# A change to a kernel

A Trainium2 kernel in Tile. Each change is traced through the code before it is run; then its result is given, and at the end why.

## The inputs

From the reference program:

~~~python
D_MODEL = 1024
BATCH = 1
SEQ = 512
DEPTH = 2
MIX_A = D_MODEL // 2
RET_HEADS = 4
RET_HEAD_DIM = (D_MODEL - MIX_A) // RET_HEADS
RET_WIDTH = RET_HEADS * RET_HEAD_DIM
IN_COLS = 2 * MIX_A + 4 * RET_WIDTH
CONV_WIDTH = 31
RET_CHUNK = 128
ROPE_BASE = 10000.0
S5_GROUP = 16
S5_GROUPS = D_MODEL // S5_GROUP
S5_STATE = 64
D_FF = 4 * D_MODEL
N_EVEN = (DEPTH + 1) // 2
N_ODD = DEPTH // 2
EPS = 1e-6
kernel_name = "hybrid_conv_retention_s5_adaln_encoder"
_drawn_inputs = setup_inputs
def setup_inputs(seed: int = 0) -> dict:
    key = jax.random.key(seed)
    ks = jax.random.split(key, 32)
    f32 = jnp.float32
    def nrm(k, shape, scale):
        return jax.random.normal(k, shape, f32) * scale
    P, G, Cg = S5_STATE, S5_GROUPS, S5_GROUP
    return {
        "x": nrm(ks[0], (BATCH, SEQ, D_MODEL), 1.0),
        "c": nrm(ks[1], (BATCH, D_MODEL), 1.0),
        "norm_g": 1.0 + nrm(ks[2], (DEPTH, 2, D_MODEL), 0.05),
        "ada_w": nrm(ks[3], (DEPTH, D_MODEL, 6 * D_MODEL), 0.5 * D_MODEL ** -0.5),
        "ada_b": nrm(ks[4], (DEPTH, 6 * D_MODEL), 0.02),
        "w_in": nrm(ks[5], (N_EVEN, D_MODEL, IN_COLS), D_MODEL ** -0.5),
        "conv_w": nrm(ks[6], (N_EVEN, CONV_WIDTH, MIX_A), CONV_WIDTH ** -0.5),
        "conv_b": nrm(ks[7], (N_EVEN, MIX_A), 0.02),
        "cln_g": 1.0 + nrm(ks[8], (N_EVEN, MIX_A), 0.05),
        "cln_b": nrm(ks[9], (N_EVEN, MIX_A), 0.02),
        "w_out": nrm(ks[10], (N_EVEN, MIX_A + RET_WIDTH, D_MODEL), (MIX_A + RET_WIDTH) ** -0.5),
        "s5_lam_re": -0.5 + nrm(ks[11], (N_ODD, 2, G, P), 0.01),
        "s5_lam_im": math.pi * jnp.arange(P, dtype=f32) + nrm(ks[12], (N_ODD, 2, G, P), 0.01),
        "s5_log_step": jax.random.uniform(ks[13], (N_ODD, 2, G), f32,
                                          math.log(1e-3), math.log(1e-1)),
        "s5_b_re": nrm(ks[14], (N_ODD, 2, G, P, Cg), (2 * Cg) ** -0.5),
        "s5_b_im": nrm(ks[15], (N_ODD, 2, G, P, Cg), (2 * Cg) ** -0.5),
        "s5_c_re": nrm(ks[16], (N_ODD, 2, G, Cg, P), 0.5),
        "s5_c_im": nrm(ks[17], (N_ODD, 2, G, Cg, P), 0.5),
        "s5_d": nrm(ks[18], (N_ODD, D_MODEL), 1.0),
        "w_glu_a": nrm(ks[19], (N_ODD, D_MODEL, D_MODEL), D_MODEL ** -0.5),
        "w_glu_b": nrm(ks[20], (N_ODD, D_MODEL, D_MODEL), D_MODEL ** -0.5),
        "w_fc1": nrm(ks[21], (DEPTH, D_MODEL, D_FF), D_MODEL ** -0.5),
        "w_fc2": nrm(ks[22], (DEPTH, D_FF, D_MODEL), D_FF ** -0.5),
        "norm_f": 1.0 + nrm(ks[23], (D_MODEL,), 0.05),
    }
def setup_inputs(seed=0):
    import zlib
    import numpy as np
    out = dict(_drawn_inputs(seed))
    spreads = {}
    factors = {'conv_b': 8.0,
     'cln_g': 7.474,
     'cln_b': 27.933,
     's5_lam_re': 200.0,
     's5_lam_im': 27.128,
     's5_log_step': 37.392,
     's5_b_re': 37.008,
     's5_b_im': 36.624,
     's5_c_re': 35.352,
     's5_c_im': 36.2}
    for name, (base, spread) in spreads.items():
        noise = np.random.default_rng([zlib.crc32(name.encode()), seed]).standard_normal(out[name].shape)
        drawn = base * np.exp(spread * noise) if base else spread * noise
        out[name] = jnp.asarray(drawn.astype(out[name].dtype))
    for name, factor in factors.items():
        out[name] = (out[name] * factor).astype(out[name].dtype)
    return out
~~~

## The kernel

This version passes the check below. Parts that the changes do not touch are left out, as marked.

~~~python
import math
import numpy as np
import concourse.bacc as bacc
import concourse.bass as bass
import concourse.tile as tile
from concourse import mybir
from contextlib import ExitStack
from concourse.bass_utils import run_bass_kernel_spmd as _run
F32 = mybir.dt.float32
F32R = mybir.dt.float32r
I32 = mybir.dt.int32
AF = mybir.ActivationFunctionType
ALU = mybir.AluOpType
MUL, ADD, SUB = ALU.mult, ALU.add, ALU.subtract
P = 128
S = 512
D = 1024
NT = D // P
FF = 4096
HEADS = 4
TAPS = 31
G = 64
L = 8
NK = S // L
EPS = 1e-6
def _units(w):
    k, m = w.shape
    v = w.reshape(k // 1024, 8, P, m // P, P)
    return np.ascontiguousarray(v.transpose(3, 0, 2, 1, 4)).reshape(m // P, k // 1024, P, 1024)
def _consts():
    half = 64
    inv = 10000.0 ** (-np.arange(0, P, 2, dtype=np.float64) / P)
    ang = np.arange(S, dtype=np.float64)[None, :] * inv[:, None]
    rope = np.empty((P, 2, S), np.float32)
    rope[:half, 0] = rope[half:, 0] = np.cos(ang)
    rope[:half, 1] = -np.sin(ang)
    rope[half:, 1] = np.sin(ang)
    gam = 1.0 - 2.0 ** (-5.0 - np.arange(HEADS, dtype=np.float64))
    dist = np.abs(np.arange(896)[None, :] - 384 - np.arange(P)[:, None]).astype(np.float64)
    dec = gam[None, :, None] ** dist[:, None, :] * P ** -0.5
    diag = np.zeros((16, G, 16), np.float32)
    diag[np.arange(16), :, np.arange(16)] = 1.0
# ... lines 43 to 51 left out
def _layout(i):
# ... lines 53 to 66 left out
    o["cvw"] = cw.reshape(P, 4 * TAPS)
    o["cvp"] = np.concatenate([f[n][0].reshape(4, P).T for n in ("conv_b", "cln_g", "cln_b")], axis=1)
    o["w_out"] = _units(f["w_out"][0])
    o["w_ga"] = _units(f["w_glu_a"][0])
    o["w_gb"] = _units(f["w_glu_b"][0])
# ... lines 72 to 74 left out
    for n in ("lam_re", "lam_im"):
        o[n] = f["s5_" + n][0].transpose(0, 2, 1).reshape(P, G)
    o["lstep"] = np.repeat(f["s5_log_step"][0][:, None, :], 64, axis=1).reshape(P, G)
    bc = [f["s5_" + n][0].transpose(0, 3, 1, 2) for n in ("c_re", "c_im")]
    bc += [f["s5_" + n][0].transpose(0, 2, 1, 3) for n in ("b_re", "b_im")]
    o["bc"] = np.stack(bc, axis=2).reshape(P, 4, 8, 128).transpose(2, 0, 1, 3)
    bt = np.stack([f["s5_" + n][0].transpose(3, 1, 0, 2).reshape(16, 16, 512) for n in ("b_re", "b_im")], axis=2)
    o["bt"] = np.repeat(bt.transpose(1, 0, 2, 3), 8, axis=1)
    o["dsk"] = np.broadcast_to(f["s5_d"][0].reshape(1, D), (16, D))
    o.update(_consts())
    return {k: np.ascontiguousarray(v) for k, v in o.items()}
def _fit(fn, lo, hi, deg):
    x = np.cos(np.pi * (np.arange(400) + 0.5) / 400) * (hi - lo) / 2 + (hi + lo) / 2
    return np.polynomial.Chebyshev.fit(x, fn(x), deg, domain=[lo, hi]).convert(
        kind=np.polynomial.Polynomial).coef
class Kern:
    def __init__(self, tc, a):
        self.tc, self.nc, self.a = tc, tc.nc, a
        self.bg = []
        self.debt = 0.0
        self.pin = False
        self.stack = ExitStack()
    def step(self, us):
        self.debt += us
        while self.debt > 0 and self.bg:
            try:
                c = next(self.bg[0])
                self.debt -= c
                self.spent = getattr(self, 'spent', 0) + c
            except StopIteration:
                self.bg.pop(0)
        if not self.bg:
            self.debt = 0.0
    def drain(self, until=None):
        while self.bg and (until is None or until in self.bg):
            self.step(1.0)
    def psum(self):
        return self.pp.tile([P, 512], F32, name="ps", tag="ps")
    def work(self, shape=(P, 512), dt=F32):
        return self.wk.tile(list(shape), dt, name="wk", tag="wk")
    def mm(self, out, lhsT, rhs, start=True, stop=True, **kw):
        i = self.nc.tensor.matmul(out, lhsT=lhsT, rhs=rhs, start=start, stop=stop, **kw)
        if self.pin:
            self.tc.keep_in_program_order(i)
        return i
    def load(self, out, src):
        self.tc.keep_in_program_order(self.nc.sync.dma_start(out, src))
    def load_unit(self, src):
        raw = self.raw.tile([P, 1024], F32, name="raw", tag="raw")
        self.load(raw, src)
        return raw
    def split_unit(self, raw):
        nc = self.nc
        hi = self.wh.tile([P, 1024], F32R, name="wh", tag="wh")
        lo = self.wl.tile([P, 1024], F32R, name="wl", tag="wl")
        nc.scalar.copy(hi, raw)
        nc.vector.tensor_tensor(lo, raw, hi.bitcast(F32), SUB)
        return hi, lo
    def unit(self, src):
        return self.split_unit(self.load_unit(src))
    def mm3(self, ps, w, k, x, first, last):
        hi, lo = w[0][:, k * P:(k + 1) * P], w[1][:, k * P:(k + 1) * P]
        self.mm(ps, hi, x[0], first, False)
        self.mm(ps, hi, x[1], False, False)
        self.mm(ps, lo, x[0], False, last)
    def gemm(self, srcs, xs, done, group=1, korder=range(8), pace=0.0):
        srcs = list(srcs)
        gs = group if isinstance(group, (list, tuple)) else [group]
        m = gi = 0
        while m < len(srcs):
            g = gs[min(gi, len(gs) - 1)]
            gi += 1
            part = srcs[m:m + g]
            ws = [self.unit(s) for s in part]
            pss = [self.psum() for _ in part]
            ks = list(korder)
            for n, k in enumerate(ks):
                for w, ps in zip(ws, pss):
                    self.mm3(ps, w, k, xs[k], n == 0, n == len(ks) - 1)
            for j, ps in enumerate(pss):
                done(m + j, ps)
                self.step(pace)
            m += len(part)
    def split(self, src, dst=None, tag=("hh", "hl")):
        nc = self.nc
        hi = self.hp.tile([P, 512], F32R, name=tag[0], tag=tag[0])
        lo = self.hp.tile([P, 512], F32R, name=tag[1], tag=tag[1])
        nc.scalar.copy(hi, src)
        nc.vector.tensor_tensor(lo, src, hi.bitcast(F32), SUB)
        return hi, lo
    def col_sums(self, ps, col, tiles):
        for b in range(4):
            for n, t in enumerate(tiles):
                self.mm(ps[:, col + b:col + b + 1], t[:, b * P:(b + 1) * P], self.one,
                        n == 0, n == len(tiles) - 1)
    def rsqrt(self, ps, n, scale):
        nc = self.nc
        v = self.sm.tile([P, 16], F32, name="rv", tag="rv")[:, :n]
        r = self.sm.tile([P, 16], F32, name="rr", tag="rr")[:, :n]
        t = self.sm.tile([P, 16], F32, name="rt", tag="rt")[:, :n]
        nc.vector.tensor_scalar(v, ps[:, :n], scale, EPS, MUL, ADD)
        nc.scalar.activation(t, v, AF.Sqrt)
        nc.vector.reciprocal(r, t)
        nc.vector.tensor_tensor(t, r, r, MUL)
        nc.vector.tensor_tensor(t, t, v, MUL)
        nc.vector.tensor_scalar(t, t, -0.5, 1.5, MUL, ADD)
        nc.vector.tensor_tensor(r, r, t, MUL)
        return r
    def bcast(self, ps, v):
        for b in range(4):
            self.mm(ps[:, b * P:(b + 1) * P], v[:, b:b + 1].broadcast_to([P, P]), self.ident)
    def add_sq(self, i, t):
        nc = self.nc
        if i == 0:
            self.ssq = self.acc.tile([P, 512], F32, name="ssq", tag="ssq")
            nc.scalar.activation(self.ssq, t, AF.Square)
        else:
            sq = self.work()
            nc.scalar.activation(sq, t, AF.Square)
            nc.vector.tensor_tensor(self.ssq, self.ssq, sq, ADD)
    def rstd(self):
        ps = self.psum()
        self.col_sums(ps, 0, [self.ssq])
        r = self.rsqrt(ps, 4, 1.0 / D)
        pb = self.psum()
        self.bcast(pb, r)
        return pb
    def norm_tile(self, i, pb, gs, sh, f32=False):
        nc = self.nc
        t = self.work()
        nc.vector.scalar_tensor_tensor(t, self.x[i], gs[:, i:i + 1], pb, MUL, MUL)
        if f32:
            h = self.work()
            nc.scalar.activation(h, t, AF.Identity, bias=sh[:, i:i + 1])
            return h
        hi = self.hp.tile([P, 512], F32R, name="hh", tag="hh")
        lo = self.hp.tile([P, 512], F32R, name="hl", tag="hl")
        nc.scalar.activation(hi, t, AF.Identity, bias=sh[:, i:i + 1])
        nc.vector.scalar_tensor_tensor(lo, t, sh[:, i:i + 1], hi.bitcast(F32), ADD, SUB)
        return hi, lo
    def ada_load(self, l, n):
        return [self.load_unit(self.a["adn"][l, n, h]) for h in range(2)]
    def ada_mm(self, blocks):
        ps = self.psum()
        for i, (l, n, raws) in enumerate(blocks):
            for h in range(2):
                for g in range(4):
                    self.mm(ps[32 * g:32 * g + 32, i * 256:(i + 1) * 256],
                            self.cT[:, 4 * h + g:4 * h + g + 1].broadcast_to([P, 32]),
                            raws[h][:, g * 256:(g + 1) * 256], h == 0, h == 1, tile_position=(0, 32 * g))
        w = 256 * len(blocks)
        row = self.sm.tile([P, 512], F32, name="adr", tag="adr")
        self.nc.scalar.copy(row[:, 0:w], ps[:, 0:w])
        for j in range(2 * len(blocks)):
            self.mm(ps[:, j:j + 1], row[:, j * P:(j + 1) * P], self.sel)
        return ps
    def ada_end(self, blocks, ps):
        nc = self.nc
        for i, (l, n, _) in enumerate(blocks):
            q = l * 48 + 2 * n
            nc.vector.tensor_tensor(self.mod[:, q:q + 2], ps[:, 2 * i:2 * i + 2], self.adab[:, q:q + 2], ADD)
            w, c = n // 4, 2 * (n % 4)
            if w in (1, 4):
                c += (2 * l + (w == 4)) * NT
                nc.vector.scalar_tensor_tensor(self.gs[:, c:c + 2], self.mod[:, q:q + 2], 1.0,
                                               self.ng[:, c:c + 2], ADD, MUL)
    def ada(self, blocks):
        self.ada_end(blocks, self.ada_mm(blocks))
    def ada_bg(self, l, ns):
        def get(n):
            return (l, n, self.ada_load(l, n))
        nxt = [get(n) for n in ns[:2]]
        for i in range(0, len(ns), 2):
            cur, nxt = nxt, []
            yield 0.0
            self.ada(cur)
            nxt = [get(n) for n in ns[i + 2:i + 4]]
            yield 0.3
    def modc(self, l, w):
        return self.mod[:, l * 48 + w * 8:l * 48 + w * 8 + 8]
    def gsc(self, l, w):
        return self.gs[:, (2 * l + w) * NT:(2 * l + w + 1) * NT]
    def mixer0(self):
        nc, tc, a = self.nc, self.tc, self.a
        with tc.tile_pool(name="mx", bufs=1) as mx:
            cvw = mx.tile([P, 4 * TAPS], F32, name="cvw")
            cvp = mx.tile([P, 12], F32, name="cvp")
            for i in range(8):
                self.add_sq(i, self.x[i])
            order = []
            for i in range(4):
                order += [a["w_av"][4 + i, 0], a["w_av"][i, 0]]
            def ld(n):
                return [(0, n, self.ada_load(0, n)), (0, n + 4, self.ada_load(0, n + 4))]
            cur = ld(0)
            pb = self.rstd()
            hs = []
            for n in range(4):
                self.ada(cur)
                for i in (2 * n, 2 * n + 1):
                    hs.append(self.norm_tile(i, pb, self.gsc(0, 0), self.modc(0, 0)))
                if n == 0:
                    ws = [self.unit(s) for s in order[:4]]
                    pss = [self.psum() for _ in ws]
                if n < 3:
                    cur = ld(n + 1)
                for k in (2 * n, 2 * n + 1):
                    for w, ps in zip(ws, pss):
                        self.mm3(ps, w, k, hs[k], k == 0, k == 7)
            self.load(cvw, a["cvw"])
            self.load(cvp, a["cvp"])
            mx2 = self.stack.enter_context(tc.tile_pool(name="mx2", bufs=1))
            rope = mx2.tile([P, 2, S], F32, name="rope")
            acc = [None] * 4
            sig = {}
            def conv(i, ap):
                ac = mx.tile([P, S], F32, name=f"cacc{i}", tag=f"cacc{i}")
                acc[i] = ac
                nc.scalar.activation(ac, ap[:, 0:S], AF.Identity, bias=cvp[:, i:i + 1],
                                     scale=cvw[:, i * TAPS:i * TAPS + 1])
                for t in range(1, TAPS):
                    nc.vector.scalar_tensor_tensor(ac, ap[:, t:t + S], cvw[:, i * TAPS + t:i * TAPS + t + 1],
                                                   ac, MUL, ADD)
                    yield 0.66
            def av_done(m, ps):
                i = m // 2
                if m % 2 == 0:
                    sg = self.work()
                    nc.scalar.activation(sg, ps, AF.Sigmoid)
                    sig[i] = sg
                    return
                ap = mx.tile([P, S + 30], F32, name="apad", tag="apad", bufs=2)
                nc.gpsimd.memset(ap[:, 0:15], 0.0)
                nc.gpsimd.memset(ap[:, S + 15:S + 30], 0.0)
                nc.vector.tensor_tensor(ap[:, 15:S + 15], ps, sig[i], MUL)
                self.bg.append(conv(i, ap))
            self.bg2 = self.ada_bg(0, list(range(8, 24)))
            def bg2():
                next(self.bg2, None)
            for m, ps in enumerate(pss):
                av_done(m, ps)
            self.gemm(order[4:], hs, lambda m, ps: (av_done(m + 4, ps), bg2()), pace=3.2)
            self.load(rope, a["k_rope"])
            qk = {}
            def rope_done(which):
                def f(m, ps):
                    t1 = self.work()
                    t2 = self.work()
                    sw = self.work()
                    nc.scalar.copy(sw[0:64], ps[64:128])
                    nc.scalar.copy(sw[64:128], ps[0:64])
                    nc.vector.tensor_tensor(t1, ps, rope[:, 0, :], MUL)
                    nc.vector.tensor_tensor(t2, sw, rope[:, 1, :], MUL)
                    r = mx2.tile([P, S], F32, name=f"{which}{m}", tag=f"{which}{m}")
                    nc.vector.tensor_tensor(r, t1, t2, ADD)
                    qk[which, m] = r
                    bg2()
                return f
            self.gemm([a["w_qk"][i, 0] for i in range(4)], hs, rope_done("q"), pace=2.6)
            self.gemm([a["w_qk"][4 + i, 0] for i in range(4)], hs, rope_done("k"), pace=2.6)
            vps = [self.psum() for _ in range(4)]
            for u in range(4):
                hi, lo = self.unit(a["w_v"][u])
                for kk in range(2):
                    k = 2 * u + kk
                    for t in range(4):
                        hh, hl = hs[k][0][:, t * P:(t + 1) * P], hs[k][1][:, t * P:(t + 1) * P]
                        wh, wl = hi[:, kk * 512:(kk + 1) * 512], lo[:, kk * 512:(kk + 1) * 512]
                        self.mm(vps[t], hh, wh, k == 0, False)
                        self.mm(vps[t], hh, wl, False, False)
                        self.mm(vps[t], hl, wh, False, k == 7)
                self.step(3.8)
                bg2()
            vt = []
            for t in range(4):
                v = mx2.tile([P, S], F32, name=f"v{t}", tag=f"v{t}")
                nc.scalar.copy(v, vps[t])
                vt.append(v)
            gt = {}
            def g_done(m, ps):
                sg = self.work()
                nc.scalar.activation(sg, ps, AF.Sigmoid)
                g = mx2.tile([P, S], F32, name=f"g{m}", tag=f"g{m}")
                nc.vector.tensor_tensor(g, ps, sg, MUL)
                gt[m] = g
            def load_dec(h):
                dec = mx2.tile([P, 896], F32, name="dec", tag="dec", bufs=3)
                self.load(dec, a["k_dec"][:, h, :])
                return dec
            decs = [load_dec(0), load_dec(1)]
            pm = {}
            rsq = []
            stat = self.psum()
            def scores(h):
                pm[h] = []
                dec = decs.pop(0)
                if h < 2:
                    decs.append(load_dec(h + 2))
                for j in range(4):
                    ps = self.psum()
                    self.mm(ps, qk["k", h][:, j * P:(j + 1) * P], qk["q", h])
                    t = mx2.tile([P, S], F32, name="pm", tag="pm", bufs=6)
                    nc.vector.tensor_tensor(t, ps, dec[:, (3 - j) * P:(3 - j) * P + S], MUL)
                    pm[h].append(t)
            def values(h):
                rp = self.psum()
                for j in range(4):
                    self.mm(rp, vt[j][:, h * P:(h + 1) * P], pm[h][j], j == 0, j == 3)
                sq = self.work()
                nc.scalar.activation(sq, rp, AF.Square)
                nc.vector.tensor_tensor(gt[h], rp, gt[h], MUL)
                self.col_sums(stat, 4 * h, [sq])
            def gate_unit(m):
                self.gemm([a["w_g"][m, 0]], hs, lambda _, ps: g_done(m, ps), pace=2.0)
            scores(0)
            for h in range(HEADS):
                gate_unit(h)
                if h < 3:
                    scores(h + 1)
                values(h)
                self.step(2.0)
                bg2()
            r = self.rsqrt(stat, 16, 1.0 / P)
            rs = []
            for h in range(HEADS):
                pb = self.psum()
                self.bcast(pb, r[:, 4 * h:4 * h + 4])
                nc.vector.tensor_tensor(gt[h], gt[h], pb, MUL)
                rs.append(self.split(gt[h]))
            self.drain()
            ps = self.psum()
            self.col_sums(ps, 0, acc)
            mean = self.sm.tile([P, 4], F32, name="mean", tag="mean")
            nc.vector.tensor_scalar(mean, ps[:, 0:4], 1.0 / 512, None, MUL)
            pm_ = self.psum()
            self.bcast(pm_, mean)
            sqs = []
            for i in range(4):
                nc.vector.tensor_tensor(acc[i], acc[i], pm_, SUB)
                sq = self.work()
                nc.scalar.activation(sq, acc[i], AF.Square)
                sqs.append(sq)
            ps = self.psum()
            self.col_sums(ps, 0, sqs)
            r = self.rsqrt(ps, 4, 1.0 / 512)
            pb = self.psum()
            self.bcast(pb, r)
            as_ = []
            for i in range(4):
                nc.vector.scalar_tensor_tensor(acc[i], acc[i], cvp[:, 4 + i:5 + i], pb, MUL, MUL)
                sg = self.work()
                nc.scalar.activation(sg, acc[i], AF.Sigmoid, bias=cvp[:, 8 + i:9 + i])
                nc.vector.scalar_tensor_tensor(acc[i], acc[i], cvp[:, 8 + i:9 + i], sg, ADD, MUL)
                as_.append(self.split(acc[i]))
            gate = self.modc(0, 2)
            def o_done(m, ps):
                xn = self.xp.tile([P, S], F32, name="x", tag="x")
                nc.vector.scalar_tensor_tensor(
                    xn.rearrange("p (j k) -> p k j", j=L), ps.rearrange("p (k j) -> p k j", j=L),
                    gate[:, m:m + 1], self.x[m].rearrange("p (k j) -> p k j", j=L), MUL, ADD)
                self.x[m] = xn
                self.add_sq(m, xn)
                bg2()
            self.gemm([a["w_out"][m, 0] for m in range(8)], as_ + rs, o_done, group=[4, 1],
                      korder=[4, 5, 6, 7, 0, 1, 2, 3])
            for _ in self.bg2:
                pass
            self.stack.pop_all().close()
    def mlp(self, l, pace=0.0, each=lambda n: None):
        nc, a = self.nc, self.a
        pb = self.rstd()
        hs = [self.norm_tile(i, pb, self.gsc(l, 1), self.modc(l, 3)) for i in range(8)]
        gate = self.modc(l, 5)
        for q in range(4):
            fs = []
            def f_done(m, ps):
                r = self.work()
                nc.scalar.activation(r, ps, AF.Relu)
                f = self.work()
                nc.scalar.activation(f, r, AF.Square)
                hi = self.fp.tile([P, 512], F32R, name="fh", tag="fh")
                lo = self.fp.tile([P, 512], F32R, name="fl", tag="fl")
                nc.scalar.copy(hi, f)
                nc.vector.tensor_tensor(lo, f, hi.bitcast(F32), SUB)
                fs.append((hi, lo))
                each(16 * q + m)
            self.gemm([a[f"fc1_{l}"][q * 8 + m, 0] for m in range(8)], hs, f_done,
                      group=[4, 1] if q == 0 else 1, pace=pace)
            def o_done(m, ps):
                nc.vector.scalar_tensor_tensor(self.x[m], ps, gate[:, m:m + 1], self.x[m], MUL, ADD)
                if q == 3:
                    self.add_sq(m, self.x[m])
                each(16 * q + 8 + m)
            self.gemm([a[f"fc2_{l}"][m, q] for m in range(8)], fs, o_done, pace=pace)
    def ops(self):
        V = self.nc.vector
        cost = [0.0]
        def charge(o):
            n = 1
            for d in o.shape[1:]:
                n *= d
            cost[0] += 0.07 + n / 960.0
        def take():
            c, cost[0] = cost[0], 0.0
            return c
        def tt(o, x, y, op=MUL):
            V.tensor_tensor(o, x, y, op)
            charge(o)
        def ts(o, x, s1, s2=None, op0=MUL, op1=None):
            V.tensor_scalar(o, x, s1, s2, op0, op1 if op1 is not None else (ADD if s2 is not None else ALU.bypass))
            charge(o)
        def stt(o, x, s, y, op0, op1):
            V.scalar_tensor_tensor(o, x, s, y, op0, op1)
            charge(o)
        def cp(o, x):
            V.tensor_copy(o, x)
            charge(o)
        def cmul(orr, oi, ar, ai, br, bi, t1, t2):
            tt(t1, ar, br)
            tt(t2, ai, bi)
            tt(orr, t1, t2, SUB)
            tt(t1, ar, bi)
            tt(t2, ai, br)
            tt(oi, t1, t2, ADD)
        return tt, ts, stt, cp, cmul, take
    def s5_powers(self, w1, w2, fr, fi, wo):
        nc, tc, a = self.nc, self.tc, self.a
        V = nc.vector
        tt, ts, stt, cp, cmul, take = self.ops()
        cnt = [0]
        def small():
            cnt[0] += 1
            return pa.tile([P, G], F32, name=f"s{cnt[0]}", tag=f"s{cnt[0]}")
        def wide():
            return pa.tile([P, 512], F32, name="wd", tag="wd", bufs=4)
        with tc.tile_pool(name="pa", bufs=1) as pa:
            t1, t2, t3, t4, t5 = (small() for _ in range(5))
            lr, li, dt, ph = small(), small(), small(), small()
            sgn = pa.tile([P, 1], F32, name="sgn")
            ki = pa.tile([P, G], I32, name="ki")
# ... lines 515 to 518 left out
            yield 0.0
            ts(lr, lr, -1e-4, None, ALU.min)
            MAGIC = 12582912.0
            ecoef = _fit(np.exp, -0.36, 0.36, 7)
            def exp(o, x):
                ts(t1, x, -150.0, 150.0, ALU.max, ALU.min)
                ts(t2, t1, float(np.float32(1 / math.log(2))), MAGIC, MUL, ADD)
                ts(t2, t2, MAGIC, None, SUB)
                c1 = 0.693359375
                stt(t1, t2, -c1, t1, MUL, ADD)
# ... lines 529 to 532 left out
                for d in range(5, 0, -1):
                    stt(t3, t3, float(ecoef[d]), t1, ADD, MUL)
                ts(t3, t3, float(ecoef[0]), None, ADD)
                yield take()
                ts(t2, t2, -252.0, 252.0, ALU.max, ALU.min)
                ts(t4, t2, 0.5, MAGIC, MUL, ADD)
                ts(t4, t4, MAGIC, None, SUB)
                tt(t2, t2, t4, SUB)
                yield take()
# ... lines 542 to 554 left out
            def parts(v, bits):
                res = []
                for _ in range(3):
                    e = math.floor(math.log2(abs(v)))
                    q = 2.0 ** (e - bits + 1)
                    p = math.floor(v / q) * q
                    res.append(p)
                    v -= p
                return res + [v]
# ... lines 564 to 585 left out
            pr = pa.tile([P, 9, G], F32, name="pr")
            pi = pa.tile([P, 9, G], F32, name="pi")
# ... lines 588 to 620 left out
            def unit(r, i):
                tt(t1, r, r)
                tt(t2, i, i)
                tt(t1, t1, t2, ADD)
                ts(t1, t1, -0.5, 1.5, MUL, ADD)
                tt(r, r, t1)
                tt(i, i, t1)
            def square(r, i):
                tt(t1, r, r)
                tt(t2, i, i)
                stt(i, i, 2.0, r, MUL, MUL)
                tt(r, t1, t2, SUB)
# ... lines 633 to 643 left out
            lo_r = pa.tile([P, G, 8], F32, name="lor")
            lo_i = pa.tile([P, G, 8], F32, name="loi")
            up_r = pa.tile([P, G, 8], F32, name="upr")
            up_i = pa.tile([P, G, 8], F32, name="upi")
# ... lines 648 to 688 left out
            B = 8
# ... lines 690 to 701 left out
    def s5_matrices(self, pl):
        nc, tc, a = self.nc, self.tc, self.a
        tt, ts, stt, cp, cmul, take = self.ops()
        w1 = pl.tile([P, 512], F32, name="w1")
        w2 = pl.tile([P, 512], F32, name="w2")
        fri = pl.tile([P, 2, G], F32, name="fri")
        wori = pl.tile([P, 2, G, 8], F32, name="wori")
# ... lines 709 to 711 left out
        B = 8
        with tc.tile_pool(name="pb", bufs=1) as pb_:
            def tl(n, shape, bufs=2):
                return pb_.tile([P] + shape, F32, name=n, tag=n, bufs=bufs)
            def load(h):
                gh = slice(h * 4, h * 4 + 4)
                pb = tl("pb", [2, 512])
                bt = tl("bt", [2, 512])
                for r in range(2):
                    nc.gpsimd.dma_start(pb[:, r, :], self.d_pw[r:r + 1, :, gh, :].rearrange(
                        "o j g q -> o j (g q)").broadcast_to([16, 8, 512]))
                nc.gpsimd.dma_start(bt, a["bt"][h])
                return pb, bt
            def load_bc(b):
                bc = tl("bc", [4, B, 16])
                nc.gpsimd.dma_start(bc.rearrange("p r g c -> p r (g c)"), a["bc"][b])
                return bc
# ... lines 729 to 793 left out
            zz = [pb_.tile([16, G, 16], F32, name=f"z{n}", tag=t, bufs=2)
# ... lines 795 to 813 left out
    def s5(self):
        nc, tc, a = self.nc, self.tc, self.a
        B = 8
        N = B * 66
        tiles = dict(bufs=1, reuse_waits="tile")
        def pin(i):
            return tc.keep_in_program_order(i)
        def tt(*args):
            pin(nc.vector.tensor_tensor(*args))
        with tc.tile_pool(name="s5", **tiles) as sp:
            def load(b):
                gsl = slice(b * B, (b + 1) * B)
                wi = sp.tile([P, B, 2, P], F32, name="wi", tag="wi", bufs=2)
                cs = sp.tile([P, 2, B, NK], F32, name="cs", tag="cs", bufs=2)
                t = sp.tile([P, B, P], F32, name="tt", tag="tt", bufs=2)
                e = sp.tile([P, B, 2, P], F32, name="e", tag="e", bufs=2)
                self.load(wi, self.d_wi[:, gsl])
                self.load(cs.rearrange("p r g k -> p r (g k)"), self.d_tab[b])
                self.load(t, self.d_t[:, gsl])
                self.load(e, self.d_e[:, gsl])
                return wi, e, t, cs
            sr = sp.tile([P, 2, B, 66], F32, name="sr")
            nc.gpsimd.memset(sr, 0.0)
            dcys = []
            for n in range(2):
                d = sp.tile([P, B, 66], F32, name=f"dcy{n}")
                nc.gpsimd.memset(d, 0.0)
                dcys.append(d)
            def decays(b):
                d = dcys[b % 2]
                m = self.m8[:, b * B:(b + 1) * B].rearrange("p (g o) -> p g o", o=1)
                nc.scalar.copy(d[0:64, :, 1:66], m[0:64].broadcast_to([64, B, 65]))
                nc.scalar.copy(d[64:128, :, 0:65], m[64:128].broadcast_to([64, B, 65]))
# ... lines 847 to 849 left out
            for i in range(8):
                h = self.norm_tile(i, pb, self.gsc(1, 0), self.modc(1, 0), f32=True)
                nc.scalar.dma_start(self.d_h[i], h)
                u = self.hp.tile([P, B, NK], F32, name="hl", tag="hl")
# ... lines 854 to 858 left out
            def inputs(b):
                wi = mats[b][0]
                sps = [self.psum(), self.psum()]
                for r in range(2):
                    for g in range(B):
                        self.mm(sps[r][:, g * NK:(g + 1) * NK], wi[:, g, r, :], us[b][:, g, :])
                return sps
            def scan(b, sps):
# ... lines 867 to 874 left out
                for r in range(2):
                    xt = sp.tile([P, 2 + N], F32, name="xt", tag=f"xt{r}", bufs=1)
# ... lines 877 to 882 left out
                for r in range(2):
                    w1, w2 = self.work(), self.work()
                    tt(p3(w1), xs[r], cc, MUL)
                    tt(p3(w2), xs[1 - r], ss, MUL)
                    o = sp.tile([P, B, NK], F32, name="hx", tag=f"hx{r}", bufs=2)
                    tt(o, p3(w1), p3(w2), SUB if r == 0 else ADD)
                    hx.append(o)
                return hx
            zraw, zs = {}, []
            def outputs(b, hx):
                _, e, t, _ = mats.pop(b)
                yp = self.psum()
                for g in range(B):
                    o = yp[:, g * NK:(g + 1) * NK]
                    self.mm(o, t[:, g, :], us[b][:, g, :], True, False)
                    self.mm(o, e[:, g, 0, :], hx[0][:, g, :], False, False)
                    self.mm(o, e[:, g, 1, :], hx[1][:, g, :], False, True)
                zy = self.work()
                pin(nc.scalar.activation(zy, yp, AF.Gelu_apprx_tanh))
                dv = self.d_z[b].rearrange("(g c) (i k) -> i c g k", g=B, i=L)
                for i in range(8):
                    nc.scalar.dma_start(dv[i], p3(zy)[16 * i:16 * i + 16])
                z = self.hp.tile([P, 512], F32R, name="hl", tag="hl")
                nc.gpsimd.dma_start(z.bitcast(F32), self.d_z[b])
                zraw[b] = z
            def halves(b):
                lo = zraw.pop(b)
                hi = self.hp.tile([P, 512], F32R, name="hh", tag="hh")
                pin(nc.scalar.copy(hi, lo.bitcast(F32)))
                tt(lo, lo.bitcast(F32), hi.bitcast(F32), SUB)
                zs.append((hi, lo))
            gate = self.modc(1, 2)
            keep = {}
            def done(n, ps):
                m = n // 2
                if n % 2 == 0:
                    sg = self.work()
                    nc.scalar.activation(sg, ps, AF.Sigmoid)
                    keep[m] = sg
                    return
                t = self.work()
                nc.vector.tensor_tensor(t, ps, keep.pop(m), MUL)
                nc.vector.scalar_tensor_tensor(self.x[m], t, gate[:, m:m + 1], self.x[m], MUL, ADD)
                self.add_sq(m, self.x[m])
            srcs = []
            for m in range(8):
                srcs += [a["w_gb"][m, 0], a["w_ga"][m, 0]]
            U, LAG = 4, 2
            raws = [self.load_unit(s) for s in srcs[:U]]
            ws, pss = [], []
            def glu(b, ws, pss):
                for w, ps in zip(ws, pss):
                    self.mm3(ps, w, b, zs[b], b == 0, b == 7)
            sps = inputs(0)
            self.pin = True
            for b in range(8):
# ... lines 939 to 945 left out
                if b >= LAG:
                    if not pss:
                        pss = [self.psum() for _ in ws]
                    halves(b - LAG)
                    glu(b - LAG, ws, pss)
                outputs(b, hx)
                if b + 2 < 8:
                    mats[b + 2] = load(b + 2)
        self.pin = False
        self.bg.append(self.ada_bg(1, list(range(12, 24))))
        with tc.tile_pool(name="wx", **tiles) as wx:
            w2, p2 = [], []
            for n in range(3):
                raw = self.load_unit(srcs[U + n])
                hi = wx.tile([P, 1024], F32R, name=f"wxh{n}")
                lo = wx.tile([P, 1024], F32R, name=f"wxl{n}")
                nc.scalar.copy(hi, raw)
                nc.vector.tensor_tensor(lo, raw, hi.bitcast(F32), SUB)
                w2.append((hi, lo))
            p2 = [self.psum() for _ in w2]
            for b in range(8 - LAG, 7):
                halves(b)
# ... lines 968 to 970 left out
            halves(7)
            glu(7, ws, pss)
            glu(7, w2, p2)
            for n, ps in enumerate(pss + p2):
                done(n, ps)
            k = U + len(w2)
            self.gemm(srcs[k:], zs, lambda n, ps: done(n + k, ps), pace=0.25)
            self.drain()
    def run(self, out):
        nc, tc, a = self.nc, self.tc, self.a
        PS, DR = bass.MemoryType.PSUM, bass.MemoryType.DRAM
        with tc.tile_pool(name="cst", bufs=1) as cst, \
                tc.tile_pool(name="xp", bufs=10) as self.xp, \
                tc.tile_pool(name="hp", bufs=8) as self.hp, \
                tc.tile_pool(name="raw", bufs=7) as self.raw, \
                tc.tile_pool(name="wh", bufs=4) as self.wh, \
                tc.tile_pool(name="wl", bufs=4) as self.wl, \
                tc.tile_pool(name="wk", bufs=8) as self.wk, \
                tc.tile_pool(name="acc", bufs=1) as self.acc, \
                tc.tile_pool(name="sm", bufs=2) as self.sm, \
                tc.tile_pool(name="dr", bufs=1, space=DR) as dr, \
                tc.tile_pool(name="pp", bufs=8, space=PS) as self.pp:
            def ct(name, shape):
                return cst.tile(shape, F32, name=name)
            self.one = ct("one", [P, 1])
            self.sel = ct("sel", [P, 1])
            nc.gpsimd.memset(self.one, 1.0)
            nc.gpsimd.memset(self.sel, 0.0)
            for g in range(4):
                nc.gpsimd.memset(self.sel[32 * g:32 * g + 1], 1.0)
            self.cT = ct("cT", [P, NT])
            cs = ct("cs", [P, NT])
            nc.sync.dma_start(self.cT, a["cT"])
            nc.scalar.activation(cs, self.cT, AF.Sigmoid)
            nc.vector.tensor_tensor(self.cT, self.cT, cs, MUL)
            self.x = []
            for i in range(8):
                x = self.xp.tile([P, S], F32, name="x", tag="x")
                nc.sync.dma_start(x, a["x"][i])
                self.x.append(x)
            self.ident = ct("ident", [P, P])
            self.ng = ct("ng", [P, 32])
            self.nf = ct("nf", [P, NT])
            self.adab = ct("adab", [P, 96])
            self.mod = ct("mod", [P, 96])
            self.gs = ct("gs", [P, 32])
            self.m8 = ct("m8", [P, G])
            nc.sync.dma_start(self.ident, a["k_id"])
            nc.sync.dma_start(self.ng, a["ng"])
            nc.sync.dma_start(self.adab, a["adab"])
            nc.sync.dma_start(self.nf, a["nf"])
            self.d_tab = dr.tile([8, P, 2, 512], F32, name="d_tab")
            self.d_pw = dr.tile([2, 8, G, P], F32, name="d_pw")
            self.d_e = dr.tile([P, G, 2, P], F32, name="d_e")
            self.d_wi = dr.tile([P, G, 2, P], F32, name="d_wi")
            self.d_kr = dr.tile([16, P, P], F32, name="d_kr")
            self.d_kk = dr.tile([16, G, 240], F32, name="d_kk")
            self.d_t = dr.tile([P, G, P], F32, name="d_t")
            self.d_h = dr.tile([8, P, 512], F32, name="d_h")
            self.d_z = dr.tile([8, P, 512], F32, name="d_z")
            self.mixer0()
            with tc.tile_pool(name="fp", bufs=8, side="right") as self.fp, tc.tile_pool(name="pl", bufs=1) as pl:
                self.bg.append(self.s5_matrices(pl))
                ada = self.ada_bg(1, list(range(12)))
                self.mlp(0, 3.4, lambda n: n % 4 == 3 and next(ada, None))
                for _ in ada:
                    pass
                print("left", len(self.bg), self.debt)
                s0 = self.spent
                self.drain()
                print("spent", s0, self.spent)
            self.s5()
            with tc.tile_pool(name="fp", bufs=8, side="right") as self.fp:
                self.mlp(1)
            pb = self.rstd()
            for i in range(8):
                o = self.work()
                nc.vector.scalar_tensor_tensor(o, self.x[i], self.nf[:, i:i + 1], pb, MUL, MUL)
                (nc.sync if i % 2 else nc.scalar).dma_start(out[i], o)
def build(body, arrays, out_shape, out_name="out"):
    nc = bacc.Bacc("TRN2", target_bir_lowering=False, num_devices=1)
    args = {n: nc.dram_tensor(n, v.shape, mybir.dt.from_np(v.dtype), kind="ExternalInput").ap()
            for n, v in arrays.items()}
    out = nc.dram_tensor(out_name, out_shape, F32, kind="ExternalOutput").ap()
    with tile.TileContext(nc, schedule_with_timeline_sim=True) as tc:
        body(tc, args, out)
    r = _run(nc, [arrays], core_ids=[0])
    return r.results[0][out_name]
def kernel(**inputs):
    arrays = _layout(inputs)
    o = build(lambda tc, a, out: Kern(tc, a).run(out), arrays, (NT, P, S))
    o = o.reshape(D, L, NK).transpose(2, 1, 0).reshape(1, S, D)
    return np.ascontiguousarray(o)
~~~

## The check

Each version is built for the chip and then run in the instruction-level simulator with its race detector on. The run must end, and the outputs must be finite and agree with the reference within bounds. A version can fail by a data race, a semaphore race, a deadlock, NaN or inf, wrong values, a read of memory that it has not written, or a refusal by the build. The simulator fills memory that was never written with NaN and refuses most reads of bytes that still belong to an earlier tile. Tile gives a tile its slot at its first write; tiles of one tag take their slots in the order in which the code first writes them, while other ready work may be reordered; a deadlock over slots is found when the kernel is built.

## Change 1, to the kernel above

~~~diff
--- before.py
+++ after.py
@@ -92,6 +92,7 @@
         self.tc, self.nc, self.a = tc, tc.nc, a
         self.bg = []
         self.debt = 0.0
+        self.fill = []
         self.pin = False
         self.stack = ExitStack()
     def step(self, us):
@@ -193,11 +194,19 @@
             nc.scalar.activation(sq, t, AF.Square)
             nc.vector.tensor_tensor(self.ssq, self.ssq, sq, ADD)
     def rstd(self):
+        fill, self.fill = self.fill, []
+        done = []
+        if fill:
+            done.append(self.ada_mm(fill[0]))
         ps = self.psum()
         self.col_sums(ps, 0, [self.ssq])
         r = self.rsqrt(ps, 4, 1.0 / D)
+        if fill:
+            done.append(self.ada_mm(fill[1]))
         pb = self.psum()
         self.bcast(pb, r)
+        for d in done:
+            self.ada_end(*d)
         return pb
     def norm_tile(self, i, pb, gs, sh, f32=False):
         nc = self.nc
@@ -225,11 +234,11 @@
         w = 256 * len(blocks)
         row = self.sm.tile([P, 512], F32, name="adr", tag="adr")
         self.nc.scalar.copy(row[:, 0:w], ps[:, 0:w])
+        return blocks, ps, row
+    def ada_end(self, blocks, ps, row):
+        nc = self.nc
         for j in range(2 * len(blocks)):
             self.mm(ps[:, j:j + 1], row[:, j * P:(j + 1) * P], self.sel)
-        return ps
-    def ada_end(self, blocks, ps):
-        nc = self.nc
         for i, (l, n, _) in enumerate(blocks):
             q = l * 48 + 2 * n
             nc.vector.tensor_tensor(self.mod[:, q:q + 2], ps[:, 2 * i:2 * i + 2], self.adab[:, q:q + 2], ADD)
@@ -239,7 +248,7 @@
                 nc.vector.scalar_tensor_tensor(self.gs[:, c:c + 2], self.mod[:, q:q + 2], 1.0,
                                                self.ng[:, c:c + 2], ADD, MUL)
     def ada(self, blocks):
-        self.ada_end(blocks, self.ada_mm(blocks))
+        self.ada_end(*self.ada_mm(blocks))
     def ada_bg(self, l, ns):
         def get(n):
             return (l, n, self.ada_load(l, n))
@@ -250,6 +259,8 @@
             self.ada(cur)
             nxt = [get(n) for n in ns[i + 2:i + 4]]
             yield 0.3
+    def ada_fill(self, l, ns):
+        self.fill = [[(l, n + i, self.ada_load(l, n + i)) for i in range(2)] for n in ns]
     def modc(self, l, w):
         return self.mod[:, l * 48 + w * 8:l * 48 + w * 8 + 8]
     def gsc(self, l, w):
@@ -308,7 +319,7 @@
                 nc.gpsimd.memset(ap[:, S + 15:S + 30], 0.0)
                 nc.vector.tensor_tensor(ap[:, 15:S + 15], ps, sig[i], MUL)
                 self.bg.append(conv(i, ap))
-            self.bg2 = self.ada_bg(0, list(range(8, 24)))
+            self.bg2 = self.ada_bg(0, list(range(8, 20)))
             def bg2():
                 next(self.bg2, None)
             for m, ps in enumerate(pss):
@@ -386,12 +397,38 @@
                 self.col_sums(stat, 4 * h, [sq])
             def gate_unit(m):
                 self.gemm([a["w_g"][m, 0]], hs, lambda _, ps: g_done(m, ps), pace=2.0)
+            as_ = []
+            def ln_mean():
+                pm_ = self.psum()
+                for i in range(4):
+                    self.mm(pm_, self.mean.broadcast_to([P, P]), acc[i], i == 0, i == 3)
+                sqs = []
+                for i in range(4):
+                    nc.vector.tensor_tensor(acc[i], acc[i], pm_, SUB)
+                    self.add_sq(i, acc[i])
+            def ln_norm():
+                ps = self.psum()
+                self.col_sums(ps, 0, [self.ssq])
+                r = self.rsqrt(ps, 4, 1.0 / 512)
+                pb = self.psum()
+                self.bcast(pb, r)
+                for i in range(4):
+                    nc.vector.scalar_tensor_tensor(acc[i], acc[i], cvp[:, 4 + i:5 + i], pb, MUL, MUL)
+                    sg = self.work()
+                    nc.scalar.activation(sg, acc[i], AF.Sigmoid, bias=cvp[:, 8 + i:9 + i])
+                    nc.vector.scalar_tensor_tensor(acc[i], acc[i], cvp[:, 8 + i:9 + i], sg, ADD, MUL)
+                    as_.append(self.split(acc[i]))
             scores(0)
             for h in range(HEADS):
                 gate_unit(h)
+                if h == 1:
+                    self.drain()
+                    ln_mean()
                 if h < 3:
                     scores(h + 1)
                 values(h)
+                if h == 2:
+                    ln_norm()
                 self.step(2.0)
                 bg2()
             r = self.rsqrt(stat, 16, 1.0 / P)
@@ -401,31 +438,6 @@
                 self.bcast(pb, r[:, 4 * h:4 * h + 4])
                 nc.vector.tensor_tensor(gt[h], gt[h], pb, MUL)
                 rs.append(self.split(gt[h]))
-            self.drain()
-            ps = self.psum()
-            self.col_sums(ps, 0, acc)
-            mean = self.sm.tile([P, 4], F32, name="mean", tag="mean")
-            nc.vector.tensor_scalar(mean, ps[:, 0:4], 1.0 / 512, None, MUL)
-            pm_ = self.psum()
-            self.bcast(pm_, mean)
-            sqs = []
-            for i in range(4):
-                nc.vector.tensor_tensor(acc[i], acc[i], pm_, SUB)
-                sq = self.work()
-                nc.scalar.activation(sq, acc[i], AF.Square)
-                sqs.append(sq)
-            ps = self.psum()
-            self.col_sums(ps, 0, sqs)
-            r = self.rsqrt(ps, 4, 1.0 / 512)
-            pb = self.psum()
-            self.bcast(pb, r)
-            as_ = []
-            for i in range(4):
-                nc.vector.scalar_tensor_tensor(acc[i], acc[i], cvp[:, 4 + i:5 + i], pb, MUL, MUL)
-                sg = self.work()
-                nc.scalar.activation(sg, acc[i], AF.Sigmoid, bias=cvp[:, 8 + i:9 + i])
-                nc.vector.scalar_tensor_tensor(acc[i], acc[i], cvp[:, 8 + i:9 + i], sg, ADD, MUL)
-                as_.append(self.split(acc[i]))
             gate = self.modc(0, 2)
             def o_done(m, ps):
                 xn = self.xp.tile([P, S], F32, name="x", tag="x")
@@ -435,10 +447,11 @@
                 self.x[m] = xn
                 self.add_sq(m, xn)
                 bg2()
-            self.gemm([a["w_out"][m, 0] for m in range(8)], as_ + rs, o_done, group=[4, 1],
-                      korder=[4, 5, 6, 7, 0, 1, 2, 3])
-            for _ in self.bg2:
-                pass
+                if m == 4:
+                    for _ in self.bg2:
+                        pass
+                    self.ada_fill(0, (20, 22))
+            self.gemm([a["w_out"][m, 0] for m in range(8)], as_ + rs, o_done, group=[4, 1])
             self.stack.pop_all().close()
     def mlp(self, l, pace=0.0, each=lambda n: None):
         nc, a = self.nc, self.a
@@ -465,6 +478,8 @@
                 if q == 3:
                     self.add_sq(m, self.x[m])
                 each(16 * q + 8 + m)
+                if q == 3 and m == 5 and l == 0:
+                    self.ada_fill(1, (8, 10))
             self.gemm([a[f"fc2_{l}"][m, q] for m in range(8)], fs, o_done, pace=pace)
     def ops(self):
         V = self.nc.vector
@@ -952,7 +967,7 @@
                 if b + 2 < 8:
                     mats[b + 2] = load(b + 2)
         self.pin = False
-        self.bg.append(self.ada_bg(1, list(range(12, 24))))
+        self.bg.append(self.ada_bg(1, list(range(12, 20))))
         with tc.tile_pool(name="wx", **tiles) as wx:
             w2, p2 = [], []
             for n in range(3):
@@ -974,8 +989,10 @@
             for n, ps in enumerate(pss + p2):
                 done(n, ps)
             k = U + len(w2)
-            self.gemm(srcs[k:], zs, lambda n, ps: done(n + k, ps), pace=0.25)
+            self.gemm(srcs[k:14], zs, lambda n, ps: done(n + k, ps), pace=0.25)
             self.drain()
+            self.ada_fill(1, (20, 22))
+            self.gemm(srcs[14:], zs, lambda n, ps: done(n + 14, ps))
     def run(self, out):
         nc, tc, a = self.nc, self.tc, self.a
         PS, DR = bass.MemoryType.PSUM, bass.MemoryType.DRAM
@@ -994,6 +1011,8 @@
                 return cst.tile(shape, F32, name=name)
             self.one = ct("one", [P, 1])
             self.sel = ct("sel", [P, 1])
+            self.mean = ct("mean", [P, 1])
+            nc.gpsimd.memset(self.mean, 1.0 / 512)
             nc.gpsimd.memset(self.one, 1.0)
             nc.gpsimd.memset(self.sel, 0.0)
             for g in range(4):
@@ -1031,8 +1050,8 @@
             self.mixer0()
             with tc.tile_pool(name="fp", bufs=8, side="right") as self.fp, tc.tile_pool(name="pl", bufs=1) as pl:
                 self.bg.append(self.s5_matrices(pl))
-                ada = self.ada_bg(1, list(range(12)))
-                self.mlp(0, 3.4, lambda n: n % 4 == 3 and next(ada, None))
+                ada = self.ada_bg(1, list(range(8)))
+                self.mlp(0, 3.4, lambda n: n % 8 == 6 and next(ada, None))
                 for _ in ada:
                     pass
                 print("left", len(self.bg), self.debt)
~~~

### Trace

1. The diff in order.
- `__init__` adds the list `self.fill`.
- `rstd` runs `ada_mm(fill[0])` first, `ada_mm(fill[1])` after `rsqrt`, and `ada_end` last. This touches tags `ps` (PSUM, 8 slots) and `adr` (2 slots).
- `ada_mm` returns the row, and the `self.sel` matmuls move into `ada_end`.
- `ada_fill` is new and loads tag `raw`, 7 slots.
- `bg2` covers n 8..19.
- `ln_mean` and `ln_norm` move the layer norm into the heads loop and touch `acc`, `ssq`, `wk`, `hh`, `hl` and `ps`.
- The old norm block and `korder` go. `o_done` calls `ada_fill(0, (20, 22))` at m = 4.
- `mlp` calls `ada_fill(1, (8, 10))` at q = 3, m = 5, for l = 0.
- `s5` background covers 12..19; then comes `ada_fill(1, (20, 22))` before the last two units.
- `self.mean` [P,1] is new, with its memset. The foreground ada of mlp(0) covers 0..7.

2. `self.mean`: `nc.gpsimd.memset(self.mean, 1.0 / 512)` runs in `run`, before `mixer0`. The name was previously a local in `mixer0`; no other `self.mean` is printed. `self.mm(pm_, self.mean.broadcast_to([P, P]), acc[i], i == 0, i == 3)` has K = 128, M = 128 and N = 512 fp32, one full bank. Every output row is the sum over 4·128 channels divided by 512, which is the old mean already broadcast. The operands are SBUF and the output is PSUM, which is what the Trainium skill's PSUM page allows TensorE.

3. Is `acc` finished when `ln_mean` reads it? The four `conv` generators enter `bg` through `av_done`, all before the q gemm. `self.drain()` at h = 1 empties `bg`, so all 31 taps of each are traced first. Tile orders the reads after those writes.

4. `ssq`, one slot: `ln_mean` calls `add_sq(0..3, acc[i])`, so i = 0 makes a new tile. The earlier `ssq` was last read by the first `rstd`'s `col_sums`. `ln_norm` at h = 2 reads the new one, and `o_done` m = 0 makes the next afterwards. The value is the sum of four squares, as `sqs` gave. This place is sound.

5. Do the `hh`/`hl` slots lock? `hs` fills all 8 slots of each tag, and `gate_unit(3)` still reads them after `ln_norm` at h = 2 has asked for four more through `self.split(acc[i])`. The first split must wait for `hs[0]`, whose last reader is the k = 0 matmul of `gate_unit(3)`. That matmul needs a `raw`, a `wh`, a `wl` and a `ps` tile. No earlier tile of those tags waits on a split: `pb` is read only by the `acc` updates, and each `sg` frees after its own update. The gate work is ready and may move ahead, so the split is late but not locked. Later `as_` and `rs` take 4 + 4 = 8 slots. `as_ + rs` keeps its index order, so dropping `korder` only alters summation order.

6. `ada_mm`/`ada_end`: the row is copied from `ps` before `self.sel` matmuls overwrite columns 0..3, with `start=True` each. Two rows are live in `rstd`, and `adr` has 2 slots. Two held PSUM tiles plus `ps` and `pb` make 4 of 8. The values arrive in time: gs for w = 4 needs n 16..19, and w = 3 needs 12..15, both in `bg2`. n 20..23 is w = 5, read as the gate after `rstd`. For l = 1, n 8..11 is w = 2, read in `s5` after its `rstd`, whose call is presumably within the omitted lines 847 to 849.

7. How many `raw` tiles does one `ada_fill` hold? `self.fill = [[(l, n + i, self.ada_load(l, n + i)) for i in range(2)] for n in ns]`, with `ada_load` returning `load_unit` for `h in range(2)`. For ns = (20, 22) that is 2 groups × 2 blocks × 2 halves = 8 tiles: r1..r4 for fill[0], r5..r8 for fill[1]. The pool is `tc.tile_pool(name="raw", bufs=7)`, and the diff leaves it so. Their only readers are the matmuls of `ada_mm` inside the next `rstd`. Thus r8 cannot be written until one of r1..r7 is released. Is the first release reachable?

8. Follow the first use. The w_out gemm runs with `group=[4, 1]`: units 0..3, then 4, 5, 6, 7 singly. `done(4)` runs `ada_fill`, so the `raw` order is: unit 4's tile, r1, ..., r8, then r9 (unit 5), r10 (unit 6), r11 (unit 7). With older tiles released, r1..r7 take seven slots. r8 waits for one of fill[0] or fill[1] to be read. r9 comes after r8 in its tag, and `load` also pins the sync DMAs with `keep_in_program_order`, so r9's load cannot pass r8's.

9. Could `ada_mm(fill[0])` run ahead to release r1? Its data needs are r1..r4 and `cT`, all present, and it does not read `ssq`. It does write a tile of its own: `ps = self.psum()`, tag `ps`. In code order that tile follows the `ps` tiles of units 5, 6 and 7, since `mlp(0)` with its `rstd` comes after the gemm. Tiles of one tag are first written in code order, so the first `ada_mm` matmul must follow the first matmul of unit 5. Eight PSUM slots do not help, because the order of first writes binds here.

10. Close the chain. Unit 5's first matmul reads `hi` from `split_unit(r9)`. r9 waits for r8, r8 waits for a release among r1..r7, the earliest release is by `ada_mm(fill[0])`, and that waits for the first write of unit 5's `ps`. Every link is a slot or tag-order wait. fill[1]'s tiles offer no escape, as their `ada_mm` is later still and needs r8 itself. Free choice of other ready work does not break it.

11. The background generator is not a rescue: at m = 4 `for _ in self.bg2: pass` has already exhausted it, so its raws are released by matmuls traced before the fill. Those precede the fill in both tags.

12. The same shape occurs twice more. In `mlp(0)`, q = 3, m = 5, eight raws are taken with fc2 units 6 and 7 still to load. In `s5`, `ada_fill(1, (20, 22))` precedes `self.gemm(srcs[14:], ...)`, two more units. Both sit later than the w_out case.

13. Weighing: layer norm arithmetic, `self.mean`, `ssq`, the `hh` reuse and the modulation ranges hold on the printed lines. The fault is eight held `raw` tiles against seven slots, with three weight units between the fill and its consumer. It does not depend on timing and is met while slots are given out. The forecast is a slot deadlock reported at build, at the w_out gemm, before any value is computed.

Verdict before the run: it deadlocks (chance of passing: 6 in 100).

### Result

The version deadlocked.

~~~text
DeadlockException: Deadlock detected!
Tile raw_2007 (needed by I-2008, InstDMACopy from kernel.py::122) is waiting for a slot of tag 'raw' (without tag= or offset=, a tile's tag is its name) of pool 'raw' (bufs=7); all of that tag's slots are held by raw_1993, raw_1995, raw_1997, raw_1999, raw_2001, raw_2003, raw_2005.
If the tiles on a line above must be live at the same time, raise bufs= for their tag or give some of them another tag.
  line 1080, in kernel: o = build(lambda tc, a, out: Kern(tc, a).run(out), arrays, (NT, P, S))
  line 1074, in build: with tile.TileContext(nc, schedule_with_timeline_sim=True) as tc:
~~~

## Trying a fix

Steps 7 to 10 found it: raw_1993 to raw_2005 are r1 to r7, filling bufs=7, and raw_2007, needed by I-2008, is r8. A fill must hold four until its consumer. In `mlp(0)`, `ada` already holds four until m = 6, so that fill must follow it.

~~~diff
--- before.py
+++ after.py
@@ -199,4 +199,5 @@
         if fill:
             done.append(self.ada_mm(fill[0]))
+            fill[1] = self.ada_get(*fill[1])
         ps = self.psum()
         self.col_sums(ps, 0, [self.ssq])
@@ -260,6 +261,8 @@
             nxt = [get(n) for n in ns[i + 2:i + 4]]
             yield 0.3
+    def ada_get(self, l, n):
+        return [(l, n + i, self.ada_load(l, n + i)) for i in range(2)]
     def ada_fill(self, l, ns):
-        self.fill = [[(l, n + i, self.ada_load(l, n + i)) for i in range(2)] for n in ns]
+        self.fill = [self.ada_get(l, ns[0]), (l, ns[1])]
     def modc(self, l, w):
         return self.mod[:, l * 48 + w * 8:l * 48 + w * 8 + 8]
@@ -479,5 +482,5 @@
                     self.add_sq(m, self.x[m])
                 each(16 * q + 8 + m)
-                if q == 3 and m == 5 and l == 0:
+                if q == 3 and m == 6 and l == 0:
                     self.ada_fill(1, (8, 10))
             self.gemm([a[f"fc2_{l}"][m, q] for m in range(8)], fs, o_done, pace=pace)
~~~

Each fill now holds four `raw` tiles, leaving three slots for its remaining weight units; the second group loads after `ada_mm(fill[0])`. At m = 6 the eighth `next(ada, None)` has already traced the last matmuls on its four tiles, so both holdings do not overlap across a unit. No tile grows. The remaining risk is the new order of loads around `rstd` in the left-out part of `s5`, or a fault that the early stop hid. Chance of passing: 85 in 100.

The patched version passed the check.

The run confirms that the three edits together cure the fault for the check; the patched version was not run on a chip. The move to m = 6 was not tested alone. "must hold four" is too strong: the size is a choice of this patch, and a smaller fill would also fit. "must follow it" holds for a fill of four, since the four of `ada` and these four exceed the seven slots while unit 6 is still to load; a fill of two would fit at m = 5. Given up is the early load of each second group, now traced inside `rstd`, and one unit of lead in `mlp(0)`.

## Why change 1 failed

The deciding rule is the stated check's: tiles of one tag are first written in the order of the code, so a consumer that takes its `ps` tile behind a weight unit cannot free the `raw` slot that this unit needs. Before the change `ada_bg` held at most four `raw` tiles over a weight unit, leaving three, and its `ada` was traced between units, not after the last one.

On a chip. The build stops while the instructions are being ordered, so no program exists and nothing reaches a chip.

The trace in hindsight. The forecast was right. Step 7 decided it by the count, and steps 8 to 10 closed the cycle. Step 10 is loose in calling every link a slot or tag-order wait: unit 5's matmul waits for its weights as data. Step 12 leaves out that in `mlp(0)` `ada` holds four more `raw` tiles at m = 5. Step 6 rested on left-out lines for the `rstd` call in `s5`, and step 8 assumed that older `raw` tiles were released; the message is consistent with the latter. In the failing version the giving out of slots stopped before the two later sites; the patched version leaves four tiles held at each. Its pass also shows that the norm block, `self.mean` and the `hh`/`hl` reuse, which are unchanged there, do not fail the check.

To carry over. When a change prefetches tiles for a later consumer, multiply out every nested loop and helper that allocates, and compare the held tiles, those that other prefetches hold at that point, and the most that are needed at one time before the consumer with `bufs`. Check also whether the consumer must take a slot of another tag behind work that still needs this one.
